# A change to a kernel

A Trainium2 kernel in raw Bass. Each change is traced through the code before it is run; then its result is given, and at the end why.

## The inputs

From the reference program:

~~~python
D_MODEL = 1024
BATCH = 1
SEQ = 1024
DEPTH = 1
DEC_BATCH = 8
DEC_SEQ = 8
PAST_LEN = 8192
PAGE_SIZE = 128
D_MIX = D_MODEL
D_S5 = D_MIX // 2
D_LRU = D_MIX - D_S5
S5_GROUP = 16
S5_GROUPS = D_S5 // S5_GROUP
S5_STATE = 64
LRU_HEADS = 8
LRU_HEAD_DIM = D_LRU // LRU_HEADS
CONV_W = 4
LRU_C = 8.0
N_MEM = 256
XA_HEADS = 4
XA_HEAD_DIM = D_MODEL // XA_HEADS
N_EXPERT_GROUPS = 4
EXPERTS_PER_GROUP = 8
N_EXPERTS = N_EXPERT_GROUPS * EXPERTS_PER_GROUP
TOP_K_IN_GROUP = 2
D_FF_EXPERT = D_MODEL // 4
EPS = 1e-6
kernel_name = "hymba_s5_rglru_hiermoe_step"
~~~

The reference program's inputs, by name, type and shape:

~~~text
x_prompt: float32 [1, 1024, 1024]
x_sample: float32 [8, 8, 1024]
mem_prompt: float32 [1, 256, 1024]
cache_mem_k: float32 [1, 8, 256, 4, 256]
cache_mem_v: float32 [1, 8, 256, 4, 256]
state_s5_re: float32 [1, 8, 32, 64]
state_s5_im: float32 [1, 8, 32, 64]
state_lru_h: float32 [1, 8, 512]
state_lru_conv: float32 [1, 8, 3, 512]
g_mix: float32 [1, 1024]
w_in: float32 [1, 1024, 1536]
s5_lam_re: float32 [1, 32, 64]
s5_lam_im: float32 [1, 32, 64]
s5_log_dt: float32 [1, 32]
s5_b_re: float32 [1, 32, 64, 16]
s5_b_im: float32 [1, 32, 64, 16]
s5_c_re: float32 [1, 32, 16, 64]
s5_c_im: float32 [1, 32, 16, 64]
s5_d: float32 [1, 32, 16]
s5_w_glu: float32 [1, 512, 512]
s5_b_glu: float32 [1, 512]
lru_conv_w: float32 [1, 4, 512]
lru_conv_b: float32 [1, 512]
lru_w_a: float32 [1, 8, 64, 64]
lru_b_a: float32 [1, 8, 64]
lru_w_x: float32 [1, 8, 64, 64]
lru_b_x: float32 [1, 8, 64]
lru_lam: float32 [1, 512]
w_out: float32 [1, 1024, 1024]
g_xa: float32 [1, 1024]
g_mem: float32 [1, 1024]
xa_w_q: float32 [1, 1024, 1024]
xa_w_k: float32 [1, 1024, 1024]
xa_w_v: float32 [1, 1024, 1024]
xa_w_o: float32 [1, 1024, 1024]
g_moe: float32 [1, 1024]
moe_w_group: float32 [1, 1024, 4]
moe_w_expert: float32 [1, 1024, 32]
moe_w_gate: float32 [1, 32, 1024, 256]
moe_w_up: float32 [1, 32, 1024, 256]
moe_w_down: float32 [1, 32, 256, 1024]
g_final: float32 [1024]
~~~

## The kernel

This version passes the check below. Parts that the changes do not touch are left out, as marked.

~~~python
import math
from contextlib import ExitStack
import concourse.bass as bass
from concourse import mybir
D = 1024
P = 128
KD = D // P
SEQ = 1024
NB, DS = 8, 8
TOK = SEQ + NB * DS
NT = (TOK + P - 1) // P
ROWS = [min(P, TOK - i * P) for i in range(NT)]
# ... lines 13 to 23 left out
NG, NE, FF = 4, 32, 256
CAP, QT = 96, 32
NR = NE * CAP // P
# ... lines 27 to 38 left out
EMPTY = 4096
# ... lines 40 to 59 left out
def hybrid_layer(nc, I, O, W):
    f32, i32, u32 = mybir.dt.float32, mybir.dt.int32, mybir.dt.uint32
    ALU, ACT, AX = mybir.AluOpType, mybir.ActivationFunctionType, mybir.AxisListType
    MUL, ADD, SUB = ALU.mult, ALU.add, ALU.subtract
    ctx = ExitStack()
    with ctx:
        def sb(name, shape, dt=f32):
            return ctx.enter_context(nc.sbuf_tensor(name, shape, dt))
        sem = {n: ctx.enter_context(nc.semaphore(n)) for n in SEMS.split()}
        bank = [ctx.enter_context(nc.psum_tensor(f"bank{b}", [P, 512], f32)) for b in range(8)]
        ident = sb("ident", [P, P])
# ... lines 71 to 85 left out
        def reg(at, *shape):
            n = 1
            for s in shape:
                n *= s
            ap = rank_a[:, at:at + n]
            if len(shape) == 1:
                return ap
            names = "abcdef"[:len(shape)]
            return ap.rearrange(f"p ({' '.join(names)}) -> p {' '.join(names)}", **dict(zip(names, shape)))
        R_KT, R_V, R_HT, R_UT, R_GL, R_XL = 0, 2048, 4096, 12800, 17152, 21504
# ... lines 96 to 137 left out
        class Count:
            def __init__(self):
                self.n = -1
            def next(self):
                self.n += 1
                return self.n
        TP, TA, MA, MD = (0, 1), (6, 7), (2, 3), (4, 5)
# ... lines 145 to 163 left out
        MA_Q = MA_Y + 8
        MA_PV = MA_Q
# ... lines 166 to 194 left out
        acc = reg(21440, 2 * NR)
# ... lines 196 to 236 left out
        idxg, idxs = slots_in[:, 0, :], slots_in[:, 1, :]
# ... lines 238 to 243 left out
        ones, tri, iota = (reg(R_UT + KD * D + P * j, P) for j in range(3))
        val = reg(R_UT + KD * D + 3 * P, 2, NT, 2)
        gth = reg(R_UT + KD * D + 3 * P + 36, NR + 1)
        lg, g8, m8g = reg(12288, NT, NE), reg(12576, NT, 8), reg(12648, NT, 8)
        eid, pos = reg(12720, NT, 2), reg(12738, NT, 2)
# ... lines 249 to 254 stand in the diff
        R_R = R_M + 5632
        R_T = R_E2 + 10240
        le, oh, prod = reg(R_T, 2, NE), reg(R_T + 64, 2, 2, NE), reg(R_T + 192, 2, 2, NE)
        aa, ac = reg(R_T + 320, 2, NE), reg(R_T + 384, NE)
# ... lines 259 to 281 left out
        RW = D + WT
        R_F = R_XL - 16
        yst = [reg(R_M + 3584 + D * s, D) for s in range(2)] + [reg(R_F, D)]
        xg = [reg(a, RW) for a in [R_F + D + RW * s for s in range(2)] + [R_E2 + 8192 + RW * s for s in range(3)]]
# ... lines 286 to 294 left out
        scratch, last_out = [xg[s][:, 0:D] for s in range(2)], xg[2][:, 0:D]
# ... lines 296 to 298 left out
        DB = [4] * (NR - 1) + [0]
        GROUPS = ((0, 1), (2, 3), (4, 5), (7, 8), (6,))
# ... lines 301 to 306 stand in the diff
        NEG = -3.0e38
        cm = lambda j: sm[:, j, :]
# ... lines 309 to 314 left out
        def _(sp):
# ... lines 316 to 324 left out
            for name, rows in VECS[9:]:
                sp.dma_start(parin[COL[name]:COL[name] + rows, :], I[name]).then_inc(sem["par_in"], 16)
            load_win(0, 0)
            load_x(3)
            for src, dst in ((I["lam_re"], q16[0:GP, 2, :]), (I["lam_im"], q16[0:GP, 3, :]), (I["log_dt"], ptmp[0:GP, 256:258])):
                sp.dma_start(dst, src).then_inc(sem["lam_in"], 16)
# ... lines 331 to 335 left out
            sp.wait_ge(sem["ma_free"], MA_U)
# ... lines 337 to 383 left out
            def weights_out(table, done):
                sp.dma_start(table[0:SEQ, :].rearrange("(i p) c -> p i c", p=P), wt[:, 0:NT - 1, :]).then_inc(sem[done], 16)
                sp.dma_start(table[SEQ:TOK, :], wt[0:ROWS[NT - 1], NT - 1, :]).then_inc(sem[done], 16)
# ... lines 387 to 430 left out
            sp.wait_ge(sem["ma_free"], MA_PV + 16)
# ... lines 432 to 434 left out
            def store_rows(s):
                i = OORDER[s]
                sp.wait_ge(sem["xn2_ok"], NT + s + 1)
                sp.dma_start(xrows[i * P:i * P + ROWS[i], 0:D], xns[s % 2][0:ROWS[i], :]).then_inc(sem[f"xn2_st{s % 2}"], 16)
            for s in range(4):
                store_rows(s)
            sp.wait_ge(sem["md_full"], out_stage(2, "m7") + 1)
            load_dn(2, 2, sem["dn_in2"])
            store_rows(4)
            sp.wait_ge(sem["md_full"], out_stage(3, "m5") + 1)
            load_gu(1, 1, sem["gu_in1"])
            store_rows(5)
# ... lines 447 to 454 stand in the diff
            sp.wait_ge(sem["md_full"], out_stage(3, "m2") + 1)
            load_gu(4, 4, sem["gu_in4"])
            store_rows(8)
            sp.wait_ge(sem["sq2_ok"], 2 * NT)
            load_dn(3, 3, sem["dn_in3"])
            sp.wait_ge(sem["xg_in1"], 16)
# ... lines 461 to 488 left out
        def _(pool):
            nc.gpsimd.memset(ident[:, :], 0.0).then_inc(sem["pool_own"], 1)
# ... lines 491 to 518 left out
            def load_kv(q):
                src = I["wk"] if q < 4 else I["wv"]
                c0 = KQ * (q % 4)
                pool.dma_start(wkv[q % 3][:, :, :], src[:, c0:c0 + KQ].rearrange("(k p) n -> p k n", p=P)).then_inc(sem[f"wkv_in{q % 3}"], 16)
            def store_k(h):
                pool.wait_ge(sem["ma_free"], kv_fills(2 * h + 1))
# ... lines 525 to 535 left out
            pool.wait_ge(sem["ma_free"], MA_KV)
            pool.dma_start(O["mem_v"].rearrange("(m p) d -> p m d", p=P), vv[:, :, :]).then_inc(sem["kv_out"], 16)
            pool.wait_ge(sem["md_full"], MDX)
            nc.gpsimd.memset(ones[:, :], 1.0).then_inc(sem["pool_own"], 1)
            nc.gpsimd.memset(tri[:, :], 1.0).then_inc(sem["pool_own"], 1)
            nc.gpsimd.iota(iota[:, :], pattern=[[1, P]], base=0, channel_multiplier=0, allow_small_or_imprecise_dtypes=True).then_inc(sem["pool_own"], 1)
            for t in range(2):
                nc.gpsimd.iota(val[:, t, :, :], pattern=[[P, NT], [TOK * t, 2]], base=-EMPTY, channel_multiplier=1, allow_small_or_imprecise_dtypes=True).then_inc(sem["pool_own"], 1)
# ... lines 544 to 554 left out
            pool.wait_ge(sem["ma_full"], MA_PV + 16)
            nc.gpsimd.memset(ac[:, :], 0.0).then_inc(sem["pool_own"], 1)
            nc.gpsimd.iota(bump[:, 0:2], pattern=[[CAP - HEAD, 2]], base=P + 2 * HEAD, channel_multiplier=0, allow_small_or_imprecise_dtypes=True).then_inc(sem["pool_own"], 1)
            nc.gpsimd.iota(bump[:, 2:4], pattern=[[-HEAD, 2]], base=HEAD, channel_multiplier=0, allow_small_or_imprecise_dtypes=True).then_inc(sem["pool_own"], 1)
            pool.wait_ge(sem["pool_own"], 20)
            nc.gpsimd.iota(ac[0:1, :], pattern=[[CAP, NE]], base=P, channel_multiplier=0, allow_small_or_imprecise_dtypes=True).then_inc(sem["consts_ok"], 1)
            pool.wait_ge(sem["xn2_st0"], 48)
            pool.wait_ge(sem["xn2_st1"], 48)
            pool.wait_ge(sem["idx_ok"], 1)
            def fetch(slot, b, done, rows=TOK):
                nc.gpsimd.indirect_dma_start(out=xg[b][:, :], out_offset=None, in_=xrows[0:rows, :],
                                             in_offset=bass.IndirectOffsetOnAxis(ap=idxg[:, slot:slot + 1], axis=0),
                                             bounds_check=rows - 1, oob_is_err=False).then_inc(sem[done], 16)
            def store(slot, b, done):
                nc.gpsimd.indirect_dma_start(out=firsts, out_offset=bass.IndirectOffsetOnAxis(ap=idxs[:, slot:slot + 1], axis=0),
                                             in_=yst[b][:, :], in_offset=None,
                                             bounds_check=TOK - 1, oob_is_err=False).then_inc(sem[done], 16)
            def weights_of(slot, b, done):
                nc.gpsimd.indirect_dma_start(out=xg[b][:, D:RW], out_offset=None, in_=wtab,
                                             in_offset=bass.IndirectOffsetOnAxis(ap=idxg[:, slot:slot + 1], axis=0),
                                             bounds_check=TOK - 1, oob_is_err=False).then_inc(sem[done], 16)
            def first_rows(slot, b, done):
                nc.gpsimd.indirect_dma_start(out=yg[b][:, :], out_offset=None, in_=firsts,
                                             in_offset=bass.IndirectOffsetOnAxis(ap=idx2[:, slot:slot + 1], axis=0),
                                             bounds_check=TOK - 1, oob_is_err=False).then_inc(sem[done], 16)
            def put(slot, src, done):
                nc.gpsimd.indirect_dma_start(out=O["y_p"], out_offset=bass.IndirectOffsetOnAxis(ap=idx2[:, slot:slot + 1], axis=0),
                                             in_=src[:, :], in_offset=None, bounds_check=SEQ - 1, oob_is_err=False).then_inc(sem[done], 16)
                nc.gpsimd.indirect_dma_start(out=O["y_s"], out_offset=bass.IndirectOffsetOnAxis(ap=idxy[:, slot:slot + 1], axis=0),
                                             in_=src[:, :], in_offset=None, bounds_check=NB * DS - 1, oob_is_err=False).then_inc(sem[done], 16)
# ... lines 585 to 605 left out
            pool.wait_ge(sem["idx_ok"], 2)
            fetch(1, 1, "xg_in1")
            fetch(2, 2, "xg_in2")
            nc.gpsimd.memset(xg[3][:, D - 4:RW], 0.0).then_inc(sem["pool_own"], 1)
            pool.wait_ge(sem["pool_own"], 21)
            fetch(3, 3, "xg_in3")
            pool.wait_ge(sem["ix_full"], NGR)
            nc.gpsimd.memset(xg[4][:, :], 0.0).then_inc(sem["pool_own"], 1)
# ... lines 614 to 620 left out
            pool.wait_ge(sem["idx_ok"], 3)
# ... lines 622 to 662 left out
                pool.wait_ge(sem["idx_ok"], 4)
# ... lines 664 to 678 left out
        def _(pe):
            tp, ta, ma, md = Count(), Count(), Count(), Count()
            def claim(ring, count, free):
                n, size = count.next(), len(ring)
                if n >= size:
                    pe.wait_ge(sem[free], n - size + 1)
                return bank[ring[n % size]]
# ... lines 686 to 706 left out
                pe.wait_ge(sem["ma_free"], kv_fills(2 * h + 1))
# ... lines 708 to 721 left out
                    pe.wait_ge(sem["tp_free"], HT_READY[ci])
# ... lines 723 to 785 left out
            pe.wait_ge(sem["tp_free"], G_TP0 + 8)
# ... lines 787 to 823 left out
            pe.wait_ge(sem["tp_free"], TP_MEM + 2 * MT)
# ... lines 825 to 893 left out
                    pe.wait_ge(sem["tp_free"], TP_XA + (8, 12)[q])
# ... lines 895 to 919 left out
            def pair_product(p, name):
                i = 2 * p
                xsum = lambda s: lambda k: pair_sum(s, i)[:, k, :]
                a_, b_, ready = {"m1": (lambda k: lhs_x(k, i), W11, 0), "m2": (lambda k: lhs_x(4 + k, i), W21, 0),
# ... lines 924 to 926 left out
                if p == 0 and name in ("m5", "m6"):
                    ready = {"m5": 5, "m6": 6}[name]
                b = xbank()
                if ready:
                    pe.wait_ge(sem["w_sum"], ready)
# ... lines 932 to 951 left out
            def scores(s, halves=(0, 1)):
                c, h = s // XH, s % XH
                if s == 0:
                    pe.wait_ge(sem["ma_free"], MA_Q)
# ... lines 956 to 974 left out
                pe.wait_ge(sem["tp_free"], ktb_n)
# ... lines 976 to 989 left out
                pe.wait_ge(sem["tp_free"], pts_n)
# ... lines 991 to 1015 left out
                pe.wait_ge(sem["tp_free"], ptr_n)
# ... lines 1017 to 1034 left out
            def out_product(p, name, k0=0, k1=4, b=None):
# ... lines 1036 to 1038 left out
                a_, b_, need = {"m1": (lambda k: lhs_o(k, i), O11, 0), "m2": (lambda k: lhs_o(4 + k, i), O21, 0),
# ... lines 1040 to 1042 left out
                if p == 0 and name in ("m3", "m5", "m6"):
                    need = WS0 + {"m3": 4, "m5": 5, "m6": 6}[name]
                if k0 == 0:
                    b = obank()
                    if need:
                        pe.wait_ge(sem["w_sum"], need)
# ... lines 1049 to 1062 left out
            for s in range(1, 8):
# ... lines 1064 to 1066 left out
                else:
                    pe.wait_ge(sem["ma_free"], MA_PV + 8)
# ... lines 1069 to 1084 left out
                    values(s, 0, ptr_n)
                    values(s, 1, ptr_n)
            def router(i):
# ... lines 1088 to 1094 stand in the diff
                return b
            def raw_t(i):
                r = ROWS[i]
                for hf in range(2):
                    pe.wait_ge(sem["md_free"], out_done(i) - (1 - hf) * (i == NT - 1))
                    b = claim(TP, tp, "tp_free")
                    for k in range(4):
                        c = (hf * 4 + k) * P
                        last = nc.tensor.transpose(b[:, k * P:k * P + r], xres[0:r, i, c:c + P], ident[0:r, 0:r])
                    last.then_inc(sem["tp_full"], 1)
            def rank(g):
                n = len(GROUPS[g])
                pe.wait_ge(sem["a_ok"], A_OK[g])
                b = bank[RKB[g]]
                nc.tensor.matmul(b[:, 0:n * NE], tri[:, :], aa[:, 0:n, :].rearrange("p i e -> p (i e)"), start=True, stop=False)
                if n == 1:
                    last = nc.tensor.matmul(b[:, 0:NE], ones[:, :], ac[:, :], start=False, stop=True)
                else:
                    nc.tensor.matmul(b[:, 0:n * NE], ones[:, :], ac[:, :].unsqueeze(1).to_broadcast([P, n, NE]), start=False, stop=False)
                    last = nc.tensor.matmul(b[:, NE:2 * NE], ones[:, :], aa[:, 0, :], start=False, stop=True)
                last.then_inc(sem["rk_full"], 1)
            def totals():
                b = bank[5][:, 0:NE]
                nc.tensor.matmul(b, ones[:, :], ac[:, :], start=True, stop=False)
                nc.tensor.matmul(b, ones[:, :], aa[:, 0, :], start=False, stop=True).then_inc(sem["rk_full"], 1)
# ... lines 1120 to 1133 stand in the diff
            def gate_up(j, k0=0, k1=KD):
                for e in experts(j):
                    pe.wait_ge(sem[f"gu_in{e % GUB}"], (e // GUB + 1) * 32)
# ... lines 1137 to 1143 stand in the diff
            def prod_t(b, full):
                for k in range(2):
                    last = nc.tensor.transpose(bank[6 + b % 2][:, k * P:k * P + P], hpr[b % 2][:, k * P:k * P + P], ident[:, :])
                last.then_inc(sem[full], 1)
            def down(j, halves=(0, 1)):
                if 0 in halves:
                    for e in experts(j):
                        pe.wait_ge(sem[f"dn_in{e % DNB}"], (e // DNB + 1) * 16)
                for nh in halves:
                    for k in range(2):
                        for t in range(4):
                            e, t0 = expert_of(j, t), QT * t
                            last = nc.tensor.matmul(bank[DB[j] + nh][t0:t0 + QT, :], htr[j % 2][:, k, t0:t0 + QT],
                                                    dn[e % DNB][:, k, nh * 512:nh * 512 + 512], start=k == 0, stop=k == 1)
                    if (j, nh) == (NR - 1, 0):
                        last.then_inc(sem["d_full"], 1)
                if 1 in halves:
                    last.then_inc(sem["d_full"], 1)
            def keep_busy(n):
                for _ in range(n):
                    nc.tensor.matmul(idle[:, 0:P], ident[:, :], ident[:, :], start=True, stop=True)
            ends = [bank[6][:, 2 * NE:2 * NE + NR], bank[7][:, 256:256 + NR]]
            def index(g):
                pe.wait_ge(sem["role_ok"], g + 1)
                for i, t in enumerate(GROUPS[g]):
                    for c in range(2):
                        last = nc.tensor.matmul(bank[6][:, 2 * NE:2 * NE + 2 * NR], ro[:, i, c, :], r48[:, i, c, :, :].rearrange("p s n -> p (s n)"),
                                                start=(i, c) == (0, 0), stop=(i, c) == (len(GROUPS[g]) - 1, 1))
                last.then_inc(sem["ix_full"], 1)
            def index_ends(g, s):
                if s == 1:
                    pe.wait_ge(sem["role_ok"], g + 1)
                for i, t in enumerate(GROUPS[g]):
                    if s == 0:
                        pe.wait_ge(sem["r48_ok"], OORDER.index(t) + 1)
                    for c in range(2):
                        last = nc.tensor.matmul(ends[s], ro_of[g][:, i, c, :], r48_of[g][:, i, c, s, :], start=(g, i, c) == (NGR - 2, 0, 0), stop=(g, c) == (NGR - 1, 1))
                if g == NGR - 1:
                    last.then_inc(sem["ix_full"], 1)
# ... lines 1183 to 1191 left out
            pe.wait_ge(sem["ma_free"], MA_PV + 16)
# ... lines 1193 to 1202 left out
            for p in range(1, 3):
# ... lines 1204 to 1206 left out
                index(p - 1)
# ... lines 1208 to 1210 left out
            bs = [obank() for nh in range(2)]
            resid_last(bs, lhs_o, wo, 0, 3)
# ... lines 1213 to 1251 stand in the diff
            gate_up(1, 4, KD)
            for j in range(1, NR):
                if j + 2 < NR:
                    n = j + 2
                    rows_t(n, n % XGB, f"xg_in{n % XGB}", (n // XGB + 1) * 16, "t_full", j * 2 + 3)
# ... lines 1257 to 1259 left out
                if j + 1 < NR:
                    pe.wait_ge(sem["t_free"], j * 2 + 4)
                    gate_up(j + 1)
                pe.wait_ge(sem["htm_ok"], j + 1)
                if j == NR - 1:
                    pe.wait_ge(sem["t_free"], 2 * NR)
# ... lines 1266 to 1275 left out
            with pe.If(pe.value_load(ctl[0:1, XT:XT + 1], min_val=0, max_val=XT) > 0):
# ... lines 1277 to 1283 left out
                last.then_inc(sem["ix_full"], 1)
                with pe.Fori(0, XT) as i:
                    rows_t(0, 0, "xg_in0", (i + 1) * 16 + 16 * len(range(0, NR, XGB)), "t_full", None)
                    pe.wait_ge(sem["xw_in"], (i + 1) * 48)
                    pe.wait_ge(sem["t_free"], i * 2 + 2 * NR + 2)
# ... lines 1289 to 1299 left out
        def _(act):
            own = Count()
            ma, ta = Count(), Count()
            def link(ins):
                ins.then_inc(sem["act_own"], 1)
                act.wait_ge(sem["act_own"], own.next() + 1)
            for name, rows in VECS[:9]:
                act.dma_start(parin[COL[name]:COL[name] + rows, :], I[name]).then_inc(sem["par_in"], 16)
# ... lines 1308 to 1314 left out
            def drain(ring, count, full, out, w, func, free, **kw):
                n = count.next()
                act.wait_ge(sem[full], n + 1)
                nc.scalar.activation(out, bank[ring[n % len(ring)]][0:out.shape[0], 0:w] if isinstance(w, int) else w(bank[ring[n % len(ring)]]), func, **kw).then_inc(sem[free], 1)
            def drain_u(ci, m):
                c0, w = CHUNKS[ci]
                drain(MA, ma, "ma_full", ut[:, m, :].rearrange("p (t k) -> p t k", t=L)[:, :, c0 // L:(c0 + w) // L],
                      lambda bk: bk[:, 0:w].rearrange("p (k t) -> p t k", t=L), ACT.Copy, "ma_free")
            def drain_x(ci, m):
                c0, w = CHUNKS[ci]
                if c0 + w <= SEQ:
                    drain(MA, ma, "ma_full", xl[:, m, 3 + c0:3 + c0 + w], w, ACT.Copy, "ma_free")
                else:
                    wp = SEQ - c0
                    act.wait_ge(sem["ma_full"], ma.n + 2)
                    link(nc.scalar.activation(xl[:, m, 3 + c0:3 + SEQ], bank[MA[(ma.n + 1) % 2]][:, 0:wp], ACT.Copy))
                    drain(MA, ma, "ma_full", xl[:, m, 3 + SEQ:].rearrange("p (s t) -> p s t", s=NB)[:, :, 3:],
# ... lines 1332 to 1385 left out
            for ci, (c0, w) in enumerate(CHUNKS):
                for m in range(CT):
                    drain(MA, ma, "ma_full", gl[:, m, c0:c0 + w], w, ACT.Gelu_apprx_tanh, "ma_free")
# ... lines 1389 to 1395 left out
            def gate_rows(c, ci):
# ... lines 1397 to 1403 left out
                for h in range(2):
                    rows_, src = slice(64 * h, 64 * h + 64), 64 * (1 - h)
# ... lines 1406 to 1416 left out
            def drain_kv(q, parts=range(MT)):
                for m in parts:
                    dst = kst[q // 2][:, m, KQ * (q % 2):KQ * (q % 2) + KQ] if q < 4 else vv[:, m, KQ * (q - 4):KQ * (q - 4) + KQ]
                    drain(MA, ma, "ma_full", dst, KQ, ACT.Copy, "ma_free")
# ... lines 1421 to 1442 left out
            for j, (t0, t1) in enumerate(TSPLIT):
                for m in range(CT):
# ... lines 1445 to 1447 left out
                    drain(MA, ma, "ma_full", sig[i % 2][:, 0:(t1 - t0) * CS], (t1 - t0) * CS, ACT.Sigmoid, "ma_free",
# ... lines 1449 to 1456 left out
            for q in range(len(QUADS)):
                drain(MA, ma, "ma_full", quarter(1, 1, q), QN, ACT.Copy, "ma_free")
# ... lines 1459 to 1474 left out
            def drain_values(s):
                for d in range(2):
                    drain(MA, ma, "ma_full", h2[:, 2 * (s % XH) + d, 512 * (s // XH):512 * (s // XH) + 512], 512, ACT.Copy, "ma_free")
            exps(0)
            for s in range(8):
# ... lines 1480 to 1486 left out
                n = ta.next()
# ... lines 1488 to 1490 left out
            group_copy(1)
            def logits(i):
# ... lines 1493 to 1499 stand in the diff
                r, s = ROWS[i], OORDER.index(i)
                act.wait_ge(sem["route_ok"], n)
# ... lines 1502 to 1517 left out
            def silu(b, done):
                nc.scalar.activation(hsil[b % 2][:, :], bank[2 + b % 2][:, 0:FF], ACT.Silu).then_inc(sem[done], 1)
            def prod_copy(b, done):
                nc.scalar.activation(htr[b % 2][:, :, :].rearrange("p k t -> p (k t)"), bank[6 + b % 2][:, 0:FF], ACT.Copy).then_inc(sem[done], 1)
# ... lines 1522 to 1595 left out
        def _(dve):
            own = Count()
            tp, md = Count(), Count()
            V = nc.vector
            def link(*ins):
                for i in ins:
                    i.then_inc(sem["dve_own"], 1)
                    own.next()
                dve.wait_ge(sem["dve_own"], own.n + 1)
# ... lines 1605 to 1608 left out
            def full():
# ... lines 1610 to 1624 left out
            def gain(cols, r, out_cols):
                for hf in range(2):
                    b = full()
                    V.tensor_tensor(out_cols(hf), b[:, :].rearrange("p (k t) -> p k t", k=4)[:, :, 0:r],
                                    cols[:, 4 * hf:4 * hf + 4].unsqueeze(2).to_broadcast([P, 4, r]), MUL).then_inc(sem["tp_free"], 1)
# ... lines 1630 to 1639 left out
            def softplus():
                dve.wait_ge(sem["spx_ok"], 1)
                z, s_, s2, acc = spt[:, 4:8], spt[:, 8:12], spt[:, 12:16], spt[:, 16:20]
# ... lines 1643 to 1653 left out
                V.tensor_scalar(m4sp, acc, -4.0, None, MUL).then_inc(sem["spx_ok"], 1)
# ... lines 1655 to 1702 left out
            V.tensor_copy(sp7[:, :, :], b[:, 0:7 * GP].rearrange("p (j g) -> p j g", j=7)).then_inc(sem["tp_free"], 1)
            dve.wait_ge(sem["tp_free"], tp.n + 1)
# ... lines 1705 to 1708 left out
                V.tensor_copy(cnat[64:128, ri, :, :], bv[64:128, :, 1, :]).then_inc(sem["tp_free"], 1)
            b = full()
            V.tensor_copy(h0t[:, :, :, :], b[:, 0:256].rearrange("p (r s g) -> p r s g", r=2, s=NB)).then_inc(sem["tp_free"], 1)
            dve.wait_ge(sem["tp_free"], tp.n + 1)
# ... lines 1713 to 1733 left out
            def conv(cs):
                dve.wait_ge(sem["ma_free"], MA_X)
                xs = [xl[:, c, 3 + SEQ:].rearrange("p (s t) -> p s t", s=NB) for c in range(CT)]
                for c in cs:
# ... lines 1738 to 1744 left out
                    for k in range(1, 4):
                        a_ = V.scalar_tensor_tensor(xc[:, c, 0:SEQ], xl[:, c, k:k + SEQ], cw[k], xc[:, c, 0:SEQ], MUL, ADD)
                        b_ = V.scalar_tensor_tensor(xcs, xs[c][:, :, k:k + DS], cw[k], xcs, MUL, ADD)
# ... lines 1748 to 1781 left out
                    V.tensor_copy(gmat[:, gp:gp + 2, :, :].rearrange("p g r n -> p (g r n)"), b[:, :]).then_inc(sem["tp_free"], 1)
# ... lines 1783 to 1819 left out
                    V.tensor_copy(kt[:, 4 * h:4 * h + 4, m * P:m * P + P], b[:, :].rearrange("p (k t) -> p k t", k=4)).then_inc(sem["tp_free"], 1)
# ... lines 1821 to 1848 left out
                    dve.wait_ge(sem["ma_free"], MA_G)
# ... lines 1850 to 1855 left out
                    dve.wait_ge(sem["ma_free"], MA_KV + i + 1)
# ... lines 1857 to 1862 left out
            V.tensor_copy(xl_t[0:108, P:2 * P], b[0:108, P:2 * P]).then_inc(sem["tp_free"], 1)
            dve.wait_ge(sem["tp_free"], tp.n + 1)
# ... lines 1865 to 1867 left out
            V.tensor_copy(s5_t[0:GP, 2:4, :], b[0:GP, 2 * P:].rearrange("p (j n) -> p j n", j=2)).then_inc(sem["tp_free"], 1)
            dve.wait_ge(sem["tp_free"], tp.n + 1)
# ... lines 1870 to 1914 left out
            def tile8_half(nh, banks=lambda n: XB[n % 4]):
# ... lines 1916 to 1918 left out
                V.tensor_tensor(xs_, xs_, bank[banks(n)][64 * nh:64 * nh + 64, :], ADD).then_inc(sem["md_free"], 1)
# ... lines 1920 to 1951 left out
            def ready(ins):
# ... lines 1953 to 1957 left out
            def own_sum(q):
                dve.wait_ge(sem["ma_free"], MA_Y + q + 1)
# ... lines 1960 to 1966 left out
            dve.wait_ge(sem["tp_free"], TP_XA + 2 * NT)
# ... lines 1968 to 2002 left out
                add(3, c22, c22).then_inc(sem["dve_own"], 1)
# ... lines 2004 to 2026 left out
            def cache_k(m):
                for hf in range(2):
                    b = full()
                    V.tensor_copy(ktb[:, 4 * hf:4 * hf + 4, m * P:m * P + P], b[:, :].rearrange("p (k t) -> p k t", k=4)).then_inc(sem["tp_free"], 1)
            def sample_pts():
                b = full()
                V.tensor_copy(pts[:, :, :], b[:, 0:2 * P].rearrange("p (m c) -> p m c", m=2)).then_inc(sem["tp_free"], 1)
# ... lines 2034 to 2036 left out
                V.tensor_copy(h2[:, :, c0:c0 + 32].rearrange("p (h d) t -> p d h t", d=2), b[:, 0:2 * P].rearrange("p (d h t) -> p d h t", d=2, h=XH)).then_inc(sem["tp_free"], 1)
# ... lines 2038 to 2042 left out
                                  b[:, :].rearrange("p (t m c) -> p t m c", t=2, m=2)).then_inc(sem["tp_free"], 1)
# ... lines 2044 to 2068 left out
            for s in range(1, 8):
# ... lines 2070 to 2079 left out
                if s == 7:
                    dve.wait_ge(sem["ma_free"], MA_PV + 8)
# ... lines 2082 to 2084 left out
            def choose(g):
                t0, n = GROUPS[g][0], len(GROUPS[g])
                dve.wait_ge(sem["ma_free"], MA_PV + 16 + max(OORDER.index(t) for t in GROUPS[g]) + 1)
# ... lines 2088 to 2101 left out
                    V.memset(aa[ROWS[8]:P, 1, :], 0.0).then_inc(sem["a_ok"], 1)
                else:
                    V.tensor_tensor(aa[:, 0:n, :], oh[:, 0:n, 0, :], oh[:, 0:n, 1, :], ADD).then_inc(sem["a_ok"], 1)
# ... lines 2105 to 2108 left out
                else:
                    late = late_of[g][:, 0:n, :]
                    link(V.tensor_scalar(lim[:, 0:n, :], e_, float(CAP), float(P + CAP), MUL, ADD), V.tensor_scalar(late, e_, 0.0, float(HEAD), ALU.is_equal, MUL))
                    link(V.tensor_tensor(lim[:, 0:n, :], lim[:, 0:n, :], late, ADD))
            def chunk_place(g):
                n = len(GROUPS[g])
                p_, at = pos[:, GROUPS[g][0]:GROUPS[g][0] + n, :], moved[:, 0:n, :]
# ... lines 2116 to 2118 left out
                link(V.tensor_scalar(t[0], p_, float(P + HEAD), float(HEAD), ALU.is_ge, MUL), V.tensor_scalar(t[1], p_, float(P + CAP), -float(CAP), ALU.is_ge, MUL),
                     V.tensor_scalar(t[2], p_, float(P + CAP + HEAD), float(CAP - HEAD), ALU.is_ge, MUL))
                link(V.tensor_tensor(at, p_, t[0], ADD), V.tensor_tensor(t[1], t[1], t[2], ADD))
                link(V.tensor_tensor(at, at, t[1], ADD))
                return at
            def heads_full():
                dve.wait_ge(sem["rk_full"], EARLY + 1)
# ... lines 2126 to 2132 stand in the diff
                dve.wait_ge(sem["a_ok"], A_OK[g])
                link(V.tensor_tensor(prod[:, 0:n, :, :], oh[:, 0:n, :, :], bank[RKB[g]][:, 0:n * NE].rearrange("p (i e) -> p i e", e=NE).unsqueeze(2).to_broadcast([P, n, 2, NE]), MUL))
                p_ = pos[:, t0:t0 + n, :]
                link(V.tensor_reduce(p_, prod[:, 0:n, :, :], AX.X, ADD))
                at = chunk_place(g)
                if 1 <= g < NGR - 1:
                    dve.wait_ge(sem["ix_full"], g)
                wide = lambda a, m: a.rearrange("p i c -> p (i c)").unsqueeze(2).to_broadcast([P, 2 * n, m])
                link(V.tensor_tensor(flat(steps[:, 0:n, :, :]), wide(at, NR + 1), gth[:, :].unsqueeze(1).to_broadcast([P, 2 * n, NR + 1]), ALU.is_ge),
                     V.tensor_tensor(over[:, 0:n, :], p_, lim[:, 0:n, :], ALU.is_lt))
                link(V.tensor_reduce(tcount[:, 0:n, :], steps[:, 0:n, :, :], AX.X, ADD),
                     V.tensor_tensor(flat(tile1[:, 0:n, :, :]), flat(steps[:, 0:n, :, 0:NR]), flat(steps[:, 0:n, :, 1:NR + 1]), SUB),
                     V.tensor_tensor(lims[:, 0, 0:n, :], over[:, 0:n, :], val[:, 0, t0:t0 + n, :], MUL))
                link(V.scalar_tensor_tensor(row[:, 0:n, :], tcount[:, 0:n, :], float(-P), at, MUL, ADD), slots_of(g, 0))
# ... lines 2147 to 2152 stand in the diff
                    for i in range(n):
                        link(V.tensor_tensor(ac[:, :], ac[:, :], aa[:, i, :], ADD))
                if g == EARLY - 1:
                    V.tensor_copy(bump[:, 4:6], bump[:, 0:2]).then_inc(sem["a_ok"], 1)
            def slots_of(g, s):
                n = len(GROUPS[g])
                return V.tensor_tensor(r48_of[g][:, 0:n, :, s, :].rearrange("p i c n -> p (i c) n"), flat(tile1_of[g][:, 0:n, :, :]),
                                       lims_of[g][:, s, 0:n, :].rearrange("p i c -> p (i c)").unsqueeze(2).to_broadcast([P, 2 * n, NR]), MUL)
            def role(g):
                t0, n = GROUPS[g][0], len(GROUPS[g])
                over, lims = over_of[g], lims_of[g]
                k_, e_, sw_ = key[:, 0:n, :], eid[:, t0:t0 + n, :], swap[:, t0:t0 + n]
                if g < EARLY:
                    link(V.tensor_tensor(k_, moved[:, 0:n, :], e_, SUB))
                    link(V.scalar_tensor_tensor(k_, k_, -8192.0, over[:, 0:n, :], ADD, MUL))
                    link(V.tensor_tensor(k_, k_, e_, ADD))
                else:
                    p_ = pos[:, t0:t0 + n, :]
                    link(V.scalar_tensor_tensor(k_, over[:, 0:n, :], float(-2 * NE), e_, MUL, ADD), V.tensor_tensor(p_, p_, late_of[g][:, 0:n, :], SUB))
                link(V.tensor_tensor(sw_, key[:, 0:n, 0], key[:, 0:n, 1], ALU.is_gt))
                if g == 3:
                    link(V.memset(swap[ROWS[8]:P, 8:9], 0.0))
                link(*[V.scalar_tensor_tensor(val[:, 1, t0:t0 + n, c], sw_, float(TOK - 2 * TOK * c), val[:, 1, t0:t0 + n, c], MUL, ADD) for c in range(2)])
                link(V.tensor_tensor(lims[:, 1, 0:n, :], over[:, 0:n, :], val[:, 1, t0:t0 + n, :], MUL))
                slots_of(g, 1).then_inc(sem["role_ok"], 1)
# ... lines 2178 to 2181 left out
            def collect(g):
                dve.wait_ge(sem["ix_full"], g + 1)
                part = bank[6][:, 2 * NE:2 * NE + 2 * NR]
                if g == 0:
# ... lines 2186 to 2200 stand in the diff
            sample_pts()
            dve.wait_ge(sem["wo_in1"], 16)
            dve.wait_ge(sem["wo_in0"], 16)
# ... lines 2204 to 2213 left out
            dve.wait_ge(sem["ma_free"], MA_PV + 16)
# ... lines 2215 to 2217 left out
            def routed(p, n):
# ... lines 2219 to 2223 left out
                if n == 2:
                    normal(2 * p - 1, NT)
                    if p >= 2:
                        collect(p - 2)
# ... lines 2228 to 2234 stand in the diff
                    routed(p, n)
                    if n == 5:
                        out_sums(p + 1)
            for n in range(5):
# ... lines 2239 to 2251 stand in the diff
            out_add(3, 8)
            gain2(6, g_moe)
# ... lines 2254 to 2270 stand in the diff
                     V.tensor_scalar(m0[:, n0:n1], v, float(TOK), None, ALU.is_lt))
                link(V.scalar_tensor_tensor(m1[:, n0:n1], v, float(2 * TOK), m0[:, n0:n1], ALU.is_lt, SUB))
                link(V.scalar_tensor_tensor(v, v, float(-TOK), far, ADD, ADD))
                link(V.tensor_copy(idx2[:, n0:n1], v), V.tensor_scalar(far, v, float(SEQ), 8192.0, ALU.is_lt, MUL))
                V.scalar_tensor_tensor(idxy[:, n0:n1], v, float(-SEQ), far, ADD, ADD).then_inc(sem["idx_ok"], 1)
# ... lines 2276 to 2293 left out
            def overflow_place():
# ... lines 2295 to 2317 left out
                dve.wait_ge(sem["ix_full"], NGR + 1)
# ... lines 2319 to 2326 left out
                V.scalar_tensor_tensor(idxy[:, NR:SLOTS], v, float(-SEQ), far, ADD, ADD).then_inc(sem["idx_ok"], 1)
# ... lines 2328 to 2331 left out
            def own_weight(slot, b, col):
                link(V.tensor_tensor(wown[:, col:col + 1], xg[b][:, D:D + 1], m0[:, slot:slot + 1], MUL),
                     V.tensor_scalar(epsz[:, col:col + 1], xg[b][:, D + 2:D + 3], 1e-37, None, ALU.max))
                V.scalar_tensor_tensor(wown[:, col:col + 1], xg[b][:, D + 1:D + 2], m1[:, slot:slot + 1], wown[:, col:col + 1], MUL, ADD).then_inc(sem["own_ok"], 1)
# ... lines 2336 to 2339 left out
            def with_row(slot, b, y):
                V.scalar_tensor_tensor(split(y), by_column(xg[b]), m1[:, slot:slot + 1], split(y), MUL, ADD).then_inc(sem["zt_ok"], 1)
# ... lines 2342 to 2352 left out
                scaled(yg[YG[c]], c)
            def late_finish(c):
# ... lines 2355 to 2360 stand in the diff
            dve.wait_ge(sem["a_ok"], A_OK[-1] + 1)
            link(V.tensor_scalar(cnt[:, 0, 0:1], cnt[:, 0, 0:1], float(HEAD), None, SUB), V.memset(cnt[:, 3, :], 0.0))
# ... lines 2363 to 2373 left out
            link(V.tensor_tensor(wdiff[:, :], wcomb[:, :, 1], wcomb[:, :, 0], SUB))
            link(V.tensor_tensor(wdiff[:, :], wdiff[:, :], swap[:, :], MUL))
# ... lines 2376 to 2382 stand in the diff
                if 1 <= j < NR - 1:
                    main_row(j - 1)
                if j + 2 < NR:
                    dve.wait_ge(sem["gu_full"], j + 1)
                    main_rows(j + 2)
# ... lines 2388 to 2408 left out
            for hf in range(2):
                dve.wait_ge(*((sem["d_full"], NR), (sem["d_full"], NR + 1))[hf])
                V.scalar_tensor_tensor(half(z3, hf), bank[DB[NR - 1] + hf][:, :], wown[:, NR - 1:NR], half(z3, hf), MUL, ADD).then_inc(sem["zh_ok"], 1)
# ... lines 2412 to 2418 left out
            with dve.If(dve.value_load(ctl[0:1, XT:XT + 1], min_val=0, max_val=XT) > 0):
                for b in range(YGB):
                    dve.wait_ge(sem[f"o_st{b}"], 32 * len(range(b, NR, YGB)))
                dve.wait_ge(sem["ya_ok"], NR)
                done = overflow_place()
# ... lines 2424 to 2430 stand in the diff
                    V.scalar_tensor_tensor(wown[:, 0:1], xg[0][:, D + 1:D + 2], m1[:, NR:NR + 1], wown[:, 0:1], MUL, ADD).then_inc(sem["own_ok"], 1)
                    dve.wait_ge(sem["silu_ok"], i + NR + 1)
# ... lines 2433 to 2437 left out
                    dve.wait_ge(sem["dve_x"], i * 4 + done + 3)
                    V.tensor_copy(m01[:, :, NR:SLOTS - 1], later).then_inc(sem["dve_x"], 1)
                    dve.wait_ge(sem["dve_x"], i * 4 + done + 4)
# ... lines 2441 to 2445 left out
def kernel(**inputs):
# ... lines 2447 to 2458 left out
    I = {"x": dram_in("x", _np.concatenate([a["x_prompt"].reshape(SEQ, D), a["x_sample"].reshape(NB * DS, D)])),
# ... lines 2460 to 2473 left out
    for name, rows in VECS:
        I[name] = dram_in(name, a[name].reshape(rows, P))
    for key, name in (("w_a", "lru_w_a"), ("w_x", "lru_w_x")):
        v = dram_in(name, a[name].reshape(CT, 2, 64, 64))
        I[key] = [v[:, h, :, :].rearrange("c i j -> i c j") for h in range(2)]
# ... lines 2479 to 2491 left out
~~~

## The check

Each version is built for the chip and then run in the instruction-level simulator with its race detector on. The run must end, and the outputs must be finite and agree with the reference within bounds. A version can fail by a data race, a semaphore race, a deadlock, NaN or inf, wrong values, a read of memory that it has not written, or a refusal by the build. The simulator fills memory that was never written with NaN and refuses most reads of bytes that still belong to an earlier tile.

## Change 1, to the kernel above

~~~diff
--- before.py
+++ after.py
@@ -249,6 +249,7 @@
         swap, wdiff = reg(12756, NT), reg(12756 + NT, NT)
         R_M = 50960 - KD * TOK
         xgt = [reg(R_M + 1024 * s, KD, P) for s in range(2)]
+        xgt_first = reg(R_XL + 4096, KD, P)
         hsil = [reg(R_M + 2048 + FF * s, FF) for s in range(2)]
         hpr = [reg(R_M + 2560 + FF * s, FF) for s in range(2)]
         htr = [reg(R_M + 3072 + FF * s, 2, P) for s in range(2)]
@@ -301,6 +302,7 @@
         NGR = len(GROUPS)
         RKB = (6, 6, 6, 6, 4)
         EARLY = len(GROUPS) - 2
+        FIRST_B = (5, 6)
         A_OK = [g + 1 + (g >= EARLY) for g in range(NGR)]
         HEAD = 64
         bump = sb("bump", [P, 6])
@@ -447,8 +449,9 @@
             sp.wait_ge(sem["md_full"], out_stage(3, "m7") + 1)
             load_gu(2, 2, sem["gu_in2"])
             sp.wait_ge(sem["md_full"], out_done(8))
+            store_rows(6)
+            sp.wait_ge(sem["xg_in0"], 16)
             load_gu(3, 3, sem["gu_in3"])
-            store_rows(6)
             sp.wait_ge(sem["md_full"], out_stage(3, "m3") + 1)
             load_dn(1, 1, sem["dn_in1"])
             store_rows(7)
@@ -1088,7 +1091,12 @@
                 if i == 0:
                     pe.wait_ge(sem["lam_in"], 96)
                 pe.wait_ge(sem["tp_free"], TP_M + 2 * OORDER.index(i) + 2)
-                b = claim(MA, ma, "ma_free")
+                if i == 6:
+                    ma.next()
+                    pe.wait_ge(sem["ma_free"], ma.n)
+                    b = bank[3]
+                else:
+                    b = claim(MA, ma, "ma_free")
                 for k in range(KD):
                     last = nc.tensor.matmul(b[0:ROWS[i], 0:NG + NE], h2[:, k, i * P:i * P + ROWS[i]], wr[:, k, :], start=k == 0, stop=k == KD - 1)
                 last.then_inc(sem["ma_full"], 1)
@@ -1120,14 +1128,14 @@
             def early_totals():
                 pe.wait_ge(sem["a_ok"], EARLY + 1)
                 nc.tensor.matmul(bank[6][:, 2 * P:2 * P + 2], ones[:, :], ac[:, 0:2], start=True, stop=True).then_inc(sem["rk_full"], 1)
-            def rows_t(b, xb, ready, need, full, free):
+            def rows_t(b, xb, ready, need, full, free, banks=(0, 1)):
                 pe.wait_ge(sem[ready], need)
                 for hf in range(2):
                     if free is not None:
                         pe.wait_ge(sem["t_free"], free + hf)
                     for k in range(4):
                         c = (hf * 4 + k) * P
-                        last = nc.tensor.transpose(bank[hf][:, k * P:k * P + P], xg[xb][:, c:c + P], ident[:, :])
+                        last = nc.tensor.transpose(bank[banks[hf]][:, k * P:k * P + P], xg[xb][:, c:c + P], ident[:, :])
                     last.then_inc(sem[full], 1)
             def experts(j):
                 return sorted({expert_of(j, t) for t in range(4)})
@@ -1137,7 +1145,7 @@
                 for k in range(k0, k1):
                     for t in range(4):
                         e, t0 = expert_of(j, t), QT * t
-                        last = nc.tensor.matmul(bank[2 + j % 2][t0:t0 + QT, :].rearrange("p (h n) -> p h n", h=2), xgt[j % 2][:, k, t0:t0 + QT],
+                        last = nc.tensor.matmul(bank[2 + j % 2][t0:t0 + QT, :].rearrange("p (h n) -> p h n", h=2), (xgt[j % 2] if j else xgt_first)[:, k, t0:t0 + QT],
                                                 gu[e % GUB][:, :, k, :], start=k == 0, stop=k == KD - 1)
                 if k1 == KD:
                     last.then_inc(sem["gu_full"], 1)
@@ -1213,39 +1221,38 @@
             raw_t(7)
             resid_last(bs, lhs_o, wo, 3, 6)
             router(7)
+            index(2)
+            early_totals()
             resid_last(bs, lhs_o, wo, 6, KD)
-            index(2)
             b = out_product(3, "m3", 0, 2)
-            early_totals()
             raw_t(8)
+            rows_t(0, 0, "xg_in0", 16, "t_full", None, FIRST_B)
             out_product(3, "m3", 2, 4, b)
-            idle = router(8)
+            router(8)
+            idle = bank[5]
             out_product(3, "m2")
             rank(3)
             raw_t(6)
-            keep_busy(4)
+            pe.wait_ge(sem["t_free"], 2)
+            gate_up(0, 0, 1)
             router(6)
-            pe.wait_ge(sem["tp_free"], tp.n + 1)
-            rows_t(0, 0, "xg_in0", 16, "t_full", None)
             index_ends(3, 0)
-            keep_busy(6)
+            gate_up(0, 1, 3)
             rank(4)
             totals()
-            pe.wait_ge(sem["t_free"], 2)
-            pe.wait_ge(sem["ma_free"], ma.n + 1)
-            gate_up(0, 0, 6)
+            gate_up(0, 3, 5)
             index_ends(4, 0)
-            gate_up(0, 6, KD)
+            gate_up(0, 5, KD)
+            index_ends(3, 1)
+            index_ends(4, 1)
             keep_busy(4)
             pe.wait_ge(sem["prod_ok"], 1)
             prod_t(0, "ht_full")
             pe.wait_ge(sem["htm_ok"], 1)
             pe.wait_ge(sem["a_ok"], A_OK[-1] + 1)
-            down(0)
-            index_ends(3, 1)
-            index_ends(4, 1)
-            keep_busy(8)
-            rows_t(1, 1, "xg_in1", 16, "t_full", 1)
+            down(0, (0,))
+            rows_t(1, 1, "xg_in1", 16, "t_full", None)
+            down(0, (1,))
             pe.wait_ge(sem["t_free"], 4)
             gate_up(1, 0, 4)
             rows_t(2, 2, "xg_in2", 16, "t_full", 3)
@@ -1493,7 +1500,7 @@
                 r = ROWS[i]
                 n = ma.next()
                 act.wait_ge(sem["ma_full"], n + 1)
-                src = bank[MA[n % 2]]
+                src = bank[MA[n % 2] if i != 6 else 3]
                 link(nc.scalar.activation(g8[0:r, i, 0:NG], src[0:r, 0:NG], ACT.Copy))
                 nc.scalar.activation(lg[0:r, i, :], src[0:r, NG:NG + NE], ACT.Copy).then_inc(sem["ma_free"], 1)
             def scale_rows(n, i):
@@ -2126,7 +2133,7 @@
                 link(V.tensor_tensor(bump[:, 4:6], bump[:, 0:2], bank[6][:, 2 * P:2 * P + 2], SUB))
                 link(V.tensor_tensor(bump[:, 4:6], bump[:, 4:6], bump[:, 2:4], ALU.max))
                 link(V.tensor_tensor(ac[0:1, 0:2], ac[0:1, 0:2], bump[0:1, 4:6], ADD))
-            def place(g):
+            def place(g, settled=True):
                 t0, n = GROUPS[g][0], len(GROUPS[g])
                 ro, r48, tile1, over, lims = ro_of[g], r48_of[g], tile1_of[g], over_of[g], lims_of[g]
                 dve.wait_ge(sem["rk_full"], A_OK[g])
@@ -2147,6 +2154,10 @@
                 for i in range(n):
                     V.tensor_tensor(ro[:, i, :, :], iota[:, :].unsqueeze(1).to_broadcast([P, 2, P]),
                                     row[:, i, :].unsqueeze(2).to_broadcast([P, 2, P]), ALU.is_equal).then_inc(sem["r48_ok"], 1)
+                if settled:
+                    settle(g)
+            def settle(g):
+                n = len(GROUPS[g])
                 if g < NGR - 2:
                     role(g)
                 if g < NGR - 1:
@@ -2186,15 +2197,15 @@
                     link(V.tensor_copy(acc[:, :], part))
                 else:
                     link(V.tensor_tensor(acc[:, :], acc[:, :], part, ADD))
-            def rows(b, done):
+            def rows(out, done, banks=(0, 1)):
                 for hf in range(2):
                     dve.wait_ge(*done(hf))
-                    V.tensor_tensor(xgt[b % 2][:, 4 * hf:4 * hf + 4, :], bank[hf][:, :].rearrange("p (k t) -> p k t", k=4),
+                    V.tensor_tensor(out[:, 4 * hf:4 * hf + 4, :], bank[banks[hf]][:, :].rearrange("p (k t) -> p k t", k=4),
                                     gmp[:, 4 * hf:4 * hf + 4].unsqueeze(2).to_broadcast([P, 4, P]), MUL).then_inc(*done(2 + hf))
             def product(b, done):
                 V.tensor_tensor(hpr[b % 2][:, :], hsil[b % 2][:, :], bank[2 + b % 2][:, FF:2 * FF], MUL).then_inc(sem[done], 1)
             def main_rows(j):
-                rows(j, lambda i: (sem["t_full"], j * 2 + (i + 1)) if i < 2 else (sem["t_free"], 1))
+                rows(xgt[j % 2] if j else xgt_first, lambda i: (sem["t_full"], j * 2 + (i + 1)) if i < 2 else (sem["t_free"], 1), (0, 1) if j else FIRST_B)
             o11, o12, o21, o22 = wo[:, 0:4, 0:512], wo[:, 0:4, 512:1024], wo[:, 4:8, 0:512], wo[:, 4:8, 512:1024]
             y1, y2, y4, y3 = (oy[name][:, :, :] for name in ("y1", "y2", "y4", "y3"))
             out_add(0, 0)
@@ -2228,7 +2239,7 @@
                 if n == 3:
                     choose(p - 1)
                 if n == 4:
-                    place(p - 1)
+                    place(p - 1, p < 3)
             for p in range(1, 3):
                 for n in range(7):
                     out_add(p, n)
@@ -2239,13 +2250,15 @@
                 out_add(3, n)
                 routed(3, n)
             gain2(7, g_moe)
+            settle(2)
             normal(7, NT)
+            collect(2)
+            heads_full()
+            V.tensor_scalar(idxg[:, 0:1], acc[:, 0:1], float(EMPTY), None, ADD).then_inc(sem["idx_ok"], 1)
             for nh in range(2):
                 tile8_half(nh, obanks)
             gain2(8, g_moe)
-            collect(2)
-            V.tensor_scalar(idxg[:, 0:1], acc[:, 0:1], float(EMPTY), None, ADD).then_inc(sem["idx_ok"], 1)
-            heads_full()
+            main_rows(0)
             out_add(3, 7)
             inverse_std(8)
             choose(3)
@@ -2254,17 +2267,16 @@
             inverse_std(6)
             place(3)
             choose(4)
-            main_rows(0)
             place(4)
             dve.wait_ge(sem["rk_full"], A_OK[-1] + 1)
             V.scalar_tensor_tensor(cnt[:, 0, :], iota[:, 0:NE], float(-CAP), bank[5][:, 0:NE], MUL, ADD).then_inc(sem["a_ok"], 1)
             dve.wait_ge(sem["ix_full"], NGR - 1)
             V.scalar_tensor_tensor(idxg[:, 1:NR], bank[6][:, 2 * NE + 1:2 * NE + NR], float(EMPTY), acc[:, 1:NR], ADD, ADD).then_inc(sem["idx_ok"], 1)
+            role(3)
+            role(4)
             dve.wait_ge(sem["idx_ok"], 2)
             dve.wait_ge(sem["silu_ok"], 1)
             product(0, "prod_ok")
-            role(3)
-            role(4)
             def row_indices(n0, n1):
                 v, far = vals[:, 0:n1 - n0], vals[:, 24:24 + n1 - n0]
                 link(V.tensor_copy(idxs[:, n0:n1], v), V.tensor_scalar(far, v, float(TOK), 8192.0, ALU.is_lt, MUL),
@@ -2355,6 +2367,7 @@
                 dve.wait_ge(sem["std2_ok"], c - (NR - 5) + 1)
                 link(V.reciprocal(rsz[:, c % 4:c % 4 + 1], rsz[:, c % 4:c % 4 + 1]))
                 scaled(yg[YG[c]], c)
+            main_rows(1)
             dve.wait_ge(sem["ix_full"], NGR)
             link(V.scalar_tensor_tensor(vals[:, 0:NR], bank[7][:, 256:256 + NR], float(EMPTY), acc[:, NR:2 * NR], ADD, ADD))
             row_indices(0, NR)
@@ -2376,7 +2389,6 @@
             link(V.tensor_tensor(wcomb[:, :, 0], wcomb[:, :, 0], wdiff[:, :], ADD), V.tensor_tensor(wcomb[:, :, 1], wcomb[:, :, 1], wdiff[:, :], SUB))
             link(V.tensor_tensor(wt[:, :, 0:2], wcomb[:, :, :], rstd[:, 0:NT].unsqueeze(2).to_broadcast([P, NT, 2]), MUL))
             V.scalar_tensor_tensor(wt[:, :, 2], rstd[:, 0:NT], EPS, rstd[:, 0:NT], MUL, MUL).then_inc(sem["wt_ok"], 1)
-            main_rows(1)
             overflow_count()
             z3 = yg[YG[NR - 1]]
             for j in range(NR):
@@ -2424,7 +2436,7 @@
                 dve.wait_ge(sem["idx_ok"], 4)
                 later = vals[:, 0:2 * (XT - 1)].rearrange("p (a n) -> p a n", a=2)
                 with dve.Fori(0, XT) as i:
-                    rows(0, lambda j: (sem["t_full"], i * 2 + (2 * NR + j + 1)) if j < 2 else (sem["t_free"], 1))
+                    rows(xgt[0], lambda j: (sem["t_full"], i * 2 + (2 * NR + j + 1)) if j < 2 else (sem["t_free"], 1))
                     V.tensor_tensor(wown[:, 0:1], xg[0][:, D:D + 1], m0[:, NR:NR + 1], MUL).then_inc(sem["dve_x"], 1)
                     V.tensor_scalar(epsz[:, 0:1], xg[0][:, D + 2:D + 3], 1e-37, None, ALU.max).then_inc(sem["dve_x"], 1)
                     dve.wait_ge(sem["dve_x"], i * 4 + done + 2)
~~~

### Trace

1. The diff, in order.
 - `xgt_first = reg(R_XL + 4096, KD, P)`: a new view, floats 25600 to 26624 of `rank_a`.
 - `FIRST_B = (5, 6)`: banks for row tile 0.
 - SP: `store_rows(6)` goes ahead of a new `xg_in0` wait, then `load_gu(3, ...)`.
 - `router(6)` uses bank 3; `logits(6)` reads bank 3.
 - `rows_t` gets `banks`; `gate_up(0)` reads `xgt_first`.
 - PE tail: `index(2)` and `early_totals` move earlier, `rows_t(0)` sits inside m3, `idle` is bank 5, `gate_up(0)` is spread out, `index_ends(.,1)` come before `prod_t(0)`, and `down(0)` is split around `rows_t(1)`.
 - DVE: `place` is split into `place` and `settle`; `collect(2)`, `heads_full`, `main_rows(0)`, `role(3)`, `role(4)` and `main_rows(1)` move.
 - `rows` takes its output and banks; the overflow loop passes `xgt[0]`.

2. Space of `xgt_first`. Is 25600 taken by the routing constants? The tuple gives `R_UT` = 12800, so `ones` is at 20992, `tri` at 21120, `iota` at 21248, `val` at 21376 and `gth` at 21412 to 21437. `acc` is 21440 to 21488. `yst[2]` is 21488 to 22512, `xg[0]` starts at 22512, and with RW near 1027 `xg[1]` ends near 24566. No printed buffer with a resolved address reaches 25600. `R_E2`, `yg`, `gu` and `dn` are laid out on omitted lines, so this stays unproven. The view's lifetime is `main_rows(0)` to the last `gate_up(0)` matmul. The DVE writes all eight k blocks, four per half, before `t_free` reaches 2, and `pe.wait_ge(sem["t_free"], 2)` precedes `gate_up(0, 0, 1)`.

3. Does the new SP order deadlock? SP waits for `xg_in0`, which needs fetch 0, hence `xn2_st0` and `xn2_st1` at 48 and `idx_ok` at 1. Stores s=0..5 supply 48 each and precede this point on SP. `idx_ok` needs settle(2), `ix_full` 3 and `rk_full` 4. PE issues `index(2)` after role_ok 3, then `early_totals` after `a_ok` 4. Both increments come from `settle(2)`, called before `collect(2)`. `load_dn(1)` and `load_gu(3)` are not needed for any of these: tile 0 has quarters of experts 0 and 1 only (CAP 96, QT 32), and `gu_in1` is loaded earlier. `md_full` out_done(8) comes after `resid_last(bs, ..., 6, KD)`, which waits only on the above. No cycle is seen.

4. Can store 6 satisfy fetch 0's wait for 48 early? Store 6 waits for xn2_ok NT+7. Its source `xns[0]` is also store 4's source, so a correct writer must first have store 4 complete; that writer's wait is not printed. The diff does not alter it.

5. Bank 6 under `rows_t(0)`. Columns 0 to 511 are overwritten. Earlier contents are rank results (0 to 63), index sums (64 to 111) and early totals (256, 257). Are they read? `collect(2)` reads its part under `link`; `heads_full` reads 256:258 under `link`; then comes the `idx_ok` increment, then fetch 0, then `xg_in0`, on which `rows_t(0)` waits. All reads finish first. The next bank 6 writer, `rank(3)`, waits for `a_ok` 5 from `choose(3)`, after `main_rows(0)` on DVE. Closed.

6. Bank 5 under `rows_t(0)`. `raw_t(8)` half 1 waits for md_free out_done(8), the second tile-8 half, so the `bs` pair is drained. m3 is open across `rows_t(0)`, and m2 follows `router(8)`, which waits on DVE only for `gain2(8)`; `main_rows(0)` comes later on DVE. If m2 lands in bank 5, a race with the reads of `main_rows(0)` follows; if m3 does, it is overwritten. The definitions of `obank` and `obanks` are left out. During this phase banks 0 and 1 serve raw transposes, 2 and 3 routers, 6 routing. The ring therefore lies in 4, 5, 7. That `tile8_half` needs `obanks` instead of `XB` shows a separate ring. With three banks and `bs` = 4, 5, m3 would take 7 and m2 4, leaving 5 free; another phase would not. The lines that decide are not printed.

7. Banks 2 and 3. `gate_up(0, 0, 1)` starts bank 2 before `router(6)`. Has the last router in bank 2 been drained? `rank(3)` precedes it on PE and waits for `a_ok` from `choose(3)`, which waits for `ma_free` covering tiles 7 and 8. So both banks are empty whatever the parity. For `router(6)`, `ma.next()` makes `ma.n` its zero-based index, and `ma_free >= ma.n` means all earlier drains. ACT reads `3` for i == 6. Interleaved groups are in different banks, so `first_mm` clears nothing foreign: the Trainium skill's "PSUM — Partial Sum Buffer" confines the clearing to one bank and the written quadrants. `gate_up(1)` in bank 3 follows the final `a_ok` wait, which follows `choose(4)` and thus the drain of `router(6)`.

8. The k pieces of `gate_up(0)` are 0..1, 1..3, 3..5, 5..8: eight in all, start at 0, stop at 7, one `gu_full`. `h2` spans 8704 floats if it ends at 50960 like `R_M`; the new buffer lets `main_rows(0)` precede `router(6)` without touching `xgt[0]`. `hsil` is written after `gu_full`, hence after `router(6)`.

9. `totals` and `idle` in bank 5. `totals` follows `rank(4)`, after both m3 and m2 adds. `keep_busy(4)` overwrites columns 0 to 127; has `cnt` been read? `index_ends(4, 1)` waits for role_ok 5, from `role(4)`, after the `cnt` instruction on DVE, whose queue is FIFO. `down(0, (1,))` follows on PE, after the `a_ok` wait as well. A later `keep_busy` call in omitted loop lines would collide with `down`, but formerly it would have collided with `gate_up`, so none is suggested.

10. Index sums. `ix_full` counts 3 from `index`, 4 at `index_ends(4,0)`, 5 at `index_ends(4,1)`. DVE reads bank 6 at 4, before `product(0)`, so `prod_t(0)` may overwrite it. The roles now precede `product(0)`, so PE's wait on `role_ok` is met before its wait on `prod_ok`. Bank 7 sums are read at ix_full 5, before any second product.

11. `rows_t(1)` has free `None` and banks 0, 1. Last user: `raw_t(6)`, read by `gain2(6)`, before `choose(4)` and the `a_ok` wait on PE. Closed. `t_full` is 3, 4; `main_rows(1)` raises `t_free` to 4; `gate_up(1, 0, 4)` and `rows_t(2)` wait 4 and 3, 4. `down(0, (0,))` makes no increment for j = 0, and the second call makes one.

12. DVE now blocks in `main_rows(1)` before its weights. PE reaches `rows_t(1)` after `htm_ok`, `a_ok`, dn 0 and 1, and `xg_in1`, all earlier than that point on DVE. An ACT wait on later DVE work before `prod_copy(0)` would deadlock; ACT's tail is omitted, and nothing printed shows one.

13. The overflow loop writes `xgt[0]` explicitly. Its matmuls wait for `xw_in` and are omitted; `gate_up` waits for `gu_in`, so it does not fit there.

14. Weighing. No printed line gives a certain fault. The riskiest access is the bank 5 transpose of `rows_t(0)` inside m3: its predecessors are closed by the `md_free` wait of `raw_t(8)`, its successor m2 by the unseen ring only. Next is the unseen occupant of 25600. The forecast is a pass, with a data race as the main alternative.

Verdict before the run: it passes the check (chance of passing: 69 in 100).

### Result

The version failed with a data race.

~~~text
PsumBankConflict: PSUM bank conflict (core 0): DVE READ(bank6) and the earlier PE WRITE(bank6) both use PSUM bank 6, partitions 0-31, and nothing orders them: the earlier instruction is PE instruction #1983 and engine DVE is only synchronized with PE instructions through #1982.
Prior Instruction I-4823 :  PE Matmult wait:S[a_ok]>=4 out=[dt.float32@bank6_set+256:[[512, 128], [1, 2]]] in=[dt.float32@arena_set+41344:[[50960, 128], [1, 2]], dt.float32@arena_set+20992:[[50960, 128], [1, 128]]] start_tensor_calc=True stop_tensor_calc=True tile_size=(128, 128) tile_position=(0, 0)  update:S[rk_full]++1
Current Instruction I-9689 : DVE TensorTensor wait:S[ix_full]>=3 out=[dt.float32@arena_set+21440:[[50960, 128], [1, 48]]] in=[dt.float32@arena_set+21440:[[50960, 128], [1, 48]], dt.float32@bank6_set+64:[[512, 128], [1, 48]]] op=AluOpType.add  update:S[dve_own]++1
~~~

## Trying a fix

The DVE add of `collect(2)` reads bank 6 columns 64 to 111 after `ix_full` 3. PE's `early_totals()` writes columns 256 and 257 of that bank, waiting only for `a_ok` 4. `settle(2)` gives `role_ok` 3 and `a_ok` 4, so PE can run `index(2)` and then the totals matmul without waiting for the read; `ix_full` 3 covers PE through #1982, not #1983. Formerly `gain2(8)` preceded `collect(2)` and waited for `raw_t(8)`, which follows the totals on PE. Moving `collect(2)` before `gain2(8)` removed that order. A repair can order the bank's write and read. The `rk_full` 4 wait in `heads_full()` covers both the totals and `index(2)`, so calling it first supplies the order with no new wait. No other printed bank 6 access shows this slip.

~~~diff
--- before.py
+++ after.py
@@ -2253,6 +2253,6 @@
             settle(2)
             normal(7, NT)
+            heads_full()
             collect(2)
-            heads_full()
             V.tensor_scalar(idxg[:, 0:1], acc[:, 0:1], float(EMPTY), None, ADD).then_inc(sem["idx_ok"], 1)
             for nh in range(2):
~~~

`heads_full()` first waits for the totals matmul, so both DVE reads of bank 6 follow both PE writes. The wait needs only `settle(2)`, which DVE has already run, so no cycle arises, and `acc` is untouched by the totals. The next writer, `rows_t(0)`, still waits behind `idx_ok` 1. Remaining risks are faults the first one hid: the `obank` ring against bank 5, the occupant of `xgt_first`, and an ACT wait behind `main_rows(1)`. Chance of passing: 78 in 100.

The patched version passed the check.

The run confirms the swap: the `rk_full` wait in `heads_full()` now stands before both DVE reads of bank 6. It cures the fault rather than quieting the check. The pass raised no fault over bank 5, `xgt_first` or ACT's tail; the patched version was not run on a chip.

## Why change 1 failed

The rule is in the Trainium skill, "PSUM — Partial Sum Buffer": accesses by two engines conflict by bank and quadrant, not by column. Before the change, the transposes of `raw_t(8)` stood between the two accesses: PE issued them after the totals, and DVE consumed them in `gain2(8)` before it read the sums. The body of `gain2` is left out; that it waits for those transposes is read from its use and from the printed `gain`.

The values on a chip could be wrong when the two overlap: that page measures `PSUM_COLLISION` even at disjoint columns, and says that colliding readers mostly get wrong data. This timing on a chip is not run.

The trace in hindsight. Step 5 is incomplete. It lists "index sums (64 to 111) and early totals (256, 257)" and rightly finds that both are read before `rows_t(0)` and `rank(3)` write the bank. It never paired the totals write with the `collect(2)` read. Step 3 had already noted that both increments come from `settle(2)`, "called before `collect(2)`", which left the write free to start before the read. Step 7 cited the PSUM page for the clearing of bits, but the trace did not apply its bank rule to this pair.

Step 14 is false where it says "No printed line gives a certain fault": the waits and the order of `early_totals()`, `settle(2)` and `collect(2)` are printed, and they leave this pair unordered. It therefore ranked the wrong risks. The bank 5 doubt of step 6 and the address doubt of step 2 are not supported by any run: the patched version keeps those lines and passes the simulator, which settles nothing about the chip.

To carry over. When a PSUM access moves ahead of a wait it once followed, pair it with every access, read or write, by another engine to the same bank and quadrant, disjoint columns included, and find the wait or chain of waits that orders each pair.
